# Weight-sum pipeline on the GpSimd queue: copies and accumulating additions of the quarter sums, their slots, semaphores and place in the head loop

A Trainium2 kernel in raw Bass, reviewed for correctness before it was run.

## The reference

~~~python
import jax, jax.numpy as jnp
from jax import lax
import numpy as np
D_MODEL = 1024
BATCH = 1
SEQ = 512
DEPTH = 1
DEC_BATCH = 1
DEC_SEQ = 32
PAST_LEN = 256
CHUNK = 64
POOL_WIDTH = 512
POOL_GROUPS = 4
POOL_GROUP_DIM = POOL_WIDTH // POOL_GROUPS
POOL_WINDOWS = (2, 4, 8, 16)
POOL_STATE = max(POOL_WINDOWS) - 1
SB_HEADS = 8
SB_HEAD_DIM = 64
SB_WIDTH = SB_HEADS * SB_HEAD_DIM
Q_BLOCK = 128
D_FF = 4 * D_MODEL
PLE_DIM = 256
IN_WIDTH = POOL_WIDTH + 3 * SB_WIDTH + 2 * D_MODEL
EPS = 1e-6
kernel_name = "stickbreak_pool_hybrid_step"
def rms_norm(x, g):
    xf = x.astype(jnp.float32)
    y = xf * lax.rsqrt(jnp.mean(xf * xf, axis=-1, keepdims=True) + EPS)
    return (y * g.astype(jnp.float32)).astype(x.dtype)
def multiscale_pool(u_hist, u, w_grp, scale):
    B, P, _ = u_hist.shape
    T = u.shape[1]
    full = jnp.concatenate([u_hist, u], axis=1)
    cs = jnp.cumsum(full.astype(jnp.float32), axis=1)
    cs = jnp.pad(cs, ((0, 0), (1, 0), (0, 0)))
    cs = cs.reshape(B, P + T + 1, POOL_GROUPS, POOL_GROUP_DIM)
    windows = jnp.array(POOL_WINDOWS, dtype=jnp.int32)
    end = P + 1 + jnp.arange(T, dtype=jnp.int32)
    start = jnp.maximum(end[:, None] - windows[None, :], 0)
    count = (end[:, None] - start).astype(jnp.float32)
    g_idx = jnp.arange(POOL_GROUPS, dtype=jnp.int32)
    cs_end = cs[:, end]
    cs_start = cs[:, start, g_idx[None, :]]
    mean = (cs_end - cs_start) / count[None, :, :, None]
    u4 = u.reshape(B, T, POOL_GROUPS, POOL_GROUP_DIM)
    y = (mean - u4.astype(jnp.float32)).astype(u.dtype)
    y = jnp.einsum('btgc,gcd->btgd', y, w_grp).reshape(B, T, POOL_WIDTH) * scale
    new_state = full[:, -POOL_STATE:]
    return y, new_state
def stick_breaking_block(q, k, v, q_pos, k_pos):
    z = jnp.einsum('bqhd,bkhd->bhqk', q.astype(jnp.float32), k.astype(jnp.float32)) * (SB_HEAD_DIM ** -0.5)
    causal = k_pos[None, :] < q_pos[:, None]
    log_not = jnp.where(causal, jax.nn.log_sigmoid(-z), 0.0)
    suffix = lax.cumsum(log_not, axis=3, reverse=True) - log_not
    a = jnp.where(causal, jnp.exp(jax.nn.log_sigmoid(z) + suffix), 0.0)
    o = jnp.einsum('bhqk,bkhd->bqhd', a, v.astype(jnp.float32))
    return o.astype(v.dtype)
def stick_breaking_prompt(q, k, v):
    B, T, H, Dh = q.shape
    nb = T // Q_BLOCK
    k_pos = jnp.arange(T, dtype=jnp.int32)
    qb = q.reshape(B, nb, Q_BLOCK, H, Dh).transpose(1, 0, 2, 3, 4)
    pos_b = k_pos.reshape(nb, Q_BLOCK)
    ob = lax.map(lambda args: stick_breaking_block(args[0], k, v, args[1], k_pos), (qb, pos_b))
    return ob.transpose(1, 0, 2, 3, 4).reshape(B, T, H, Dh)
def layer(x, p, pool_hist, k_hist, v_hist, is_prompt,
          g_mix, w_in, b_gate, w_pool_grp, pool_scale, w_pool_up, w_sb_up, w_out,
          g_mlp, w_up, w_down, g_ple, w_ple_gate, w_ple_proj):
    B, T, _ = x.shape
    P = k_hist.shape[1]
    xn = rms_norm(x, g_mix)
    h = xn @ w_in
    u, q, k, v, gates = jnp.split(
        h, [POOL_WIDTH, POOL_WIDTH + SB_WIDTH, POOL_WIDTH + 2 * SB_WIDTH, POOL_WIDTH + 3 * SB_WIDTH], axis=-1)
    gates = jax.nn.sigmoid((gates + b_gate).astype(jnp.float32)).astype(x.dtype)
    gate_a, gate_b = jnp.split(gates, 2, axis=-1)
    y_pool, pool_new = multiscale_pool(pool_hist, u, w_pool_grp, pool_scale)
    q = q.reshape(B, T, SB_HEADS, SB_HEAD_DIM)
    k = k.reshape(B, T, SB_HEADS, SB_HEAD_DIM)
    v = v.reshape(B, T, SB_HEADS, SB_HEAD_DIM)
    if is_prompt:
        o = stick_breaking_prompt(q, k, v)
    else:
        k_all = jnp.concatenate([k_hist, k], axis=1)
        v_all = jnp.concatenate([v_hist, v], axis=1)
        k_pos = jnp.arange(P + T, dtype=jnp.int32)
        q_pos = P + jnp.arange(T, dtype=jnp.int32)
        o = stick_breaking_block(q, k_all, v_all, q_pos, k_pos)
    y_sb = o.reshape(B, T, SB_WIDTH)
    merged = gate_a * (y_pool @ w_pool_up) + gate_b * (y_sb @ w_sb_up)
    x = x + merged @ w_out
    x = x + jnp.square(jax.nn.relu(rms_norm(x, g_mlp) @ w_up)) @ w_down
    x = x + jax.nn.sigmoid(rms_norm(x, g_ple) @ w_ple_gate) * (p @ w_ple_proj)
    return x, k, v, pool_new
def setup_inputs(seed: int = 0) -> dict:
    key = jax.random.key(seed)
    ks = jax.random.split(key, 24)
    f32 = jnp.float32
    def nrm(k, shape, scale):
        return jax.random.normal(k, shape, f32) * scale
    return {
        "x_prompt": nrm(ks[0], (BATCH, SEQ, D_MODEL), 1.0),
        "x_sample": nrm(ks[1], (DEC_BATCH, DEC_SEQ, D_MODEL), 1.0),
        "cache_k": nrm(ks[2], (DEPTH, DEC_BATCH, PAST_LEN, SB_HEADS, SB_HEAD_DIM), 1.0),
        "cache_v": nrm(ks[3], (DEPTH, DEC_BATCH, PAST_LEN, SB_HEADS, SB_HEAD_DIM), 1.0),
        "state_pool": nrm(ks[4], (DEPTH, DEC_BATCH, POOL_STATE, POOL_WIDTH), 1.0),
        "p_prompt": nrm(ks[5], (DEPTH, BATCH, SEQ, PLE_DIM), 1.0),
        "p_sample": nrm(ks[6], (DEPTH, DEC_BATCH, DEC_SEQ, PLE_DIM), 1.0),
        "g_mix": 1.0 + nrm(ks[7], (DEPTH, D_MODEL), 0.05),
        "w_in": nrm(ks[8], (DEPTH, D_MODEL, IN_WIDTH), D_MODEL ** -0.5),
        "b_gate": nrm(ks[9], (DEPTH, 2 * D_MODEL), 0.1),
        "w_pool_grp": nrm(ks[10], (DEPTH, POOL_GROUPS, POOL_GROUP_DIM, POOL_GROUP_DIM), POOL_GROUP_DIM ** -0.5),
        "pool_scale": 1.0 + nrm(ks[11], (DEPTH, POOL_WIDTH), 0.1),
        "w_pool_up": nrm(ks[12], (DEPTH, POOL_WIDTH, D_MODEL), POOL_WIDTH ** -0.5),
        "w_sb_up": nrm(ks[13], (DEPTH, SB_WIDTH, D_MODEL), SB_WIDTH ** -0.5),
        "w_out": nrm(ks[14], (DEPTH, D_MODEL, D_MODEL), D_MODEL ** -0.5),
        "g_mlp": 1.0 + nrm(ks[15], (DEPTH, D_MODEL), 0.05),
        "w_up": nrm(ks[16], (DEPTH, D_MODEL, D_FF), D_MODEL ** -0.5),
        "w_down": nrm(ks[17], (DEPTH, D_FF, D_MODEL), D_FF ** -0.5),
        "g_ple": 1.0 + nrm(ks[18], (DEPTH, D_MODEL), 0.05),
        "w_ple_gate": nrm(ks[19], (DEPTH, D_MODEL, D_MODEL), D_MODEL ** -0.5),
        "w_ple_proj": nrm(ks[20], (DEPTH, PLE_DIM, D_MODEL), PLE_DIM ** -0.5),
        "g_final": 1.0 + nrm(ks[21], (D_MODEL,), 0.05),
    }
def reference(x_prompt, x_sample, cache_k, cache_v, state_pool, p_prompt, p_sample,
              g_mix, w_in, b_gate, w_pool_grp, pool_scale, w_pool_up, w_sb_up, w_out,
              g_mlp, w_up, w_down, g_ple, w_ple_gate, w_ple_proj, g_final):
    xp, xs = x_prompt, x_sample
    empty_pool = jnp.zeros((xp.shape[0], 0, POOL_WIDTH), xp.dtype)
    empty_kv = jnp.zeros((xp.shape[0], 0, SB_HEADS, SB_HEAD_DIM), xp.dtype)
    kp_l, vp_l, pp_l, ks_l, vs_l, ps_l = [], [], [], [], [], []
    for d in range(DEPTH):
        weights = (g_mix[d], w_in[d], b_gate[d], w_pool_grp[d], pool_scale[d], w_pool_up[d], w_sb_up[d],
                   w_out[d], g_mlp[d], w_up[d], w_down[d], g_ple[d], w_ple_gate[d], w_ple_proj[d])
        xp, kp, vp, pp = layer(xp, p_prompt[d], empty_pool, empty_kv, empty_kv, True, *weights)
        xs, ksm, vsm, psm = layer(xs, p_sample[d], state_pool[d], cache_k[d], cache_v[d], False, *weights)
        kp_l.append(kp); vp_l.append(vp); pp_l.append(pp)
        ks_l.append(ksm); vs_l.append(vsm); ps_l.append(psm)
    y_prompt = rms_norm(xp, g_final)
    y_sample = rms_norm(xs, g_final)
    k_prompt = jnp.stack(kp_l); v_prompt = jnp.stack(vp_l); pool_prompt = jnp.stack(pp_l)
    k_sample = jnp.stack(ks_l); v_sample = jnp.stack(vs_l); pool_sample = jnp.stack(ps_l)
    return (y_prompt, y_sample, k_prompt, v_prompt, pool_prompt, k_sample, v_sample, pool_sample)
_drawn_inputs = setup_inputs
def setup_inputs(seed=0):
    import zlib
    import numpy as np
    out = dict(_drawn_inputs(seed))
    spreads = {}
    factors = {'b_gate': 2.691, 'g_ple': 23.213}
    for name, (base, spread) in spreads.items():
        noise = np.random.default_rng([zlib.crc32(name.encode()), seed]).standard_normal(out[name].shape)
        drawn = base * np.exp(spread * noise) if base else spread * noise
        out[name] = __import__('jax').numpy.asarray(drawn.astype(out[name].dtype))
    for name, factor in factors.items():
        out[name] = (out[name] * factor).astype(out[name].dtype)
    return out
~~~

## The kernel before

This version passed the check below.

Parts that the change does not touch are left out, as marked.

~~~python
from contextlib import ExitStack
import numpy as np
import concourse.bass as bass
from concourse import mybir
ALU = mybir.AluOpType
ACT = mybir.ActivationFunctionType
F32 = mybir.dt.float32
F32R = mybir.dt.float32r
P = 128
D_MODEL = 1024
SEQ = 512
DEC = 32
PAST = 256
TOK = SEQ + DEC
HALF = TOK // 2
HEADS = 8
DH = 64
PAIRS = HEADS * DH // P
GROUPS = 4
WINDOWS = (2, 4, 8, 16)
STATE = max(WINDOWS) - 1
D_FF = 4 * D_MODEL
PLE = 256
EPS = 1e-6
KT = D_MODEL // P
QB = SEQ // P
S1_PER = 8
T_MIX = PAIRS * S1_PER
T_OUT = T_MIX + KT
T_MLP = T_OUT + KT
CHUNKS = D_FF // D_MODEL
T_UP = 7
SEVENS = CHUNKS - 1
T_CHUNK = 4 * T_UP
T_PLE = T_MLP + SEVENS * T_CHUNK + 2 * T_UP + KT
N_TILES = T_PLE + 2 * (T_UP + 1)
W_RING = 4
RAW_RING = 2
AHEAD = W_RING - 1
N_GRP = (T_MIX - 1, T_MIX, T_MIX + 2, T_MIX + 3)
N_GATE = T_MIX + 1
N_MIX = T_MIX + GROUPS
N_VS = N_MIX + KT // 2
N_POOL = [N_MIX + m + (m >= KT // 2) for m in range(KT)]
N_ATT = N_MIX + KT + 1
N_OUT = N_ATT + KT
ORDER = (0, 4, 1, 5, 2, 6, 3, 7)
PROJ_ORDER = (0, 1, 4, 5, 2, 3, 6, 7)
POOL_LAST = (0, 1)
SIDES = ("A11", "S1", "S2", "S4", "S3", "A12", "A22")
NT1, B11, B21, B22, NT2, T3, T4 = range(7)
OPERAND = (B11, NT1, NT2, B22, T3, B21, T4)
IN_X = (True, False, True, False, True, False, True)
OPENS = (True, True, False, False, False, True, False)
BY_ACT = (True, True, True, False, False, False, False)
UP_GROUPS = 2 * CHUNKS
LOADS = SIDES
QUARTERS = ("A11", "A21", "A22", "A12")
RAW_BUFS = 6
SUMS = ("S1", "S2", "S3", "S4")
SUM_STEPS = ((("S1", "A21"), ("S3", "A21"), ("S2", "A11"), ("S4", "A12")), (("S1", "A22"), ("S3", "A11")),
             (("S2", "S1"),), (("S4", "S2"),))
SUM_GROUPS = tuple((what, 2 * c + e) for c in range(CHUNKS) for what in ("up", "dn") if what == "up" or c < SEVENS
                   for e in range(2)) + (("ple", 0), ("ple", 1))
SUM_PAD = 16
X_QUARTER = {"A11": (0, 0), "S1": (1, 1), "S2": (0, 1), "S4": (0, 1), "S3": (1, 1), "A12": (0, 0), "A22": (1, 0)}
HI_ORDER = ("hi B22", "sq B22", "hi B11", "sq B11", "sq B12", "hi B21", "sq B21", "hi NT1", "hi T3", "hi NT2", "hi T4")
T_ORDER = ("NT1", "T3", "NT2", "T4")
LO_ORDER = ("B22", "B11", "NT1", "B21", "NT2", "T3", "T4")
def nth_hi(g, what):
    return len(HI_ORDER) * g + HI_ORDER.index(what) + 1
def nth_t(g, what):
    return len(T_ORDER) * g + T_ORDER.index(what) + 1
def nth_lo(g, what):
    return len(LO_ORDER) * g + LO_ORDER.index(what) + 1
def stage_results():
    seq = [(("out", q), result_slot(N_OUT + q), False) for q in range(KT)]
# ... lines 78 to 97 left out
LAST_ORDER = ([("ple", 1, s) for s in range(5)] + [("pj", 1, 0), ("pj", 1, 1), ("ple", 1, 5), ("pj", 0, 0),
              ("stat3", 1), ("ple", 1, 6), ("pj", 0, 1), ("stat3", 0)])
LAST_STEPS = 2
PLE_PLACE = ((0, 1, 2, 3, 4, 5, 6, 7), (0, 1, 2, 3, 4, 6, 7, 5))
# ... lines 102 to 127 left out
STAGED_LOADS = staged_loads()
LOAD = {name: n for n, name in enumerate(STAGED_LOADS)}
# ... lines 130 to 146 left out
Z_OFF = (0, 512, 1024, 896)
Z_LEN = tuple(SEQ - P * b for b in range(QB))
Z_COLS = sum(Z_LEN)
ZS = HEADS * DEC
PADW = STATE + SEQ + STATE + DEC
U_PROMPT = STATE
U_STATE = STATE + SEQ
U_SAMPLE = U_STATE + STATE
LOG_EXP = "natural_log_exp_and_others"
SIGMOID = "sigmoid_and_others"
# ... lines 157 to 185 left out
STAGED = stage_results()
NTH = {name: N_OUT + i for i, (name, _, _) in enumerate(STAGED)}
N_END = N_OUT + len(STAGED)
# ... lines 189 to 194 left out
def hybrid_step_kernel(nc, w_tiles, x_t, p_t, ck_t, cv, state_t, w_grp, vecs,
                       y_t, k_t, v_t, pool_t):
    sums_t = nc.dram_tensor("sums_t", (len(SUMS) * len(SUM_GROUPS), P, KT * P + SUM_PAD), F32, kind="Internal").ap()
    sums_t = sums_t[:, :, 0:KT * P]
    ctx = ExitStack()
    with ctx:
        def sb(name, shape, dt=F32):
            return ctx.enter_context(nc.sbuf_tensor(name, shape, dt))
        def sem(name):
            return ctx.enter_context(nc.semaphore(name))
# ... lines 205 to 220 left out
        MIXER, ATTEND = 4 * KT * TOK * 4, 4 * (GROUPS * PADW + PAIRS * TOK + 2 * PAIRS * PAST + 2 * TOK
                                               + 2 * PAIRS * DEC + PAIRS * DEC + SEQ + 2 * P)
        rest = ctx.enter_context(nc.sbuf_tensor("rest", [P, (MIXER + ATTEND) // 4], F32))
# ... lines 224 to 256 left out
        psum = ctx.enter_context(nc.psum_tensor("psum", [P, 8, 512], F32))
# ... lines 258 to 279 left out
        GOF = KT * TOK - GROUPS * P
        SOF = GOF - Z_COLS
        QOF, QLO, VOF = 0, 2 * SEQ, 3 * SEQ
        KOF, MOF = 0, 2 * TOK
        assert VOF + 2 * QB * P <= SOF and 2 * SEQ <= MOF and MOF + 2 * TOK <= SOF
        v_parts = b_hi[:, VOF:VOF + 2 * QB * P].rearrange("p (b n d) -> p b n d", b=QB, d=DH)
        V_HI, V_LO = slice(0, 4, 3), slice(1, 3)
# ... lines 287 to 304 left out
        B_PLACE = {"B11": 0, "B21": 1, "B22": 2, "T3": 3}
        T_HI = {("NT1", 0): 1, ("NT1", 1): 2, ("NT2", 0): 3, ("NT2", 1): 4, ("T4", 0): 5, ("T4", 1): 6}
        T_LO = {("NT1", 0): ev_r[:, 0, :], ("NT1", 1): ev_r[:, 1, :], ("NT2", 0): ev_r[:, 2, :],
                ("NT2", 1): work_r[:, 0, :], ("T4", 0): work_r[:, 1, :], ("T4", 1): t_more[:, 0, :]}
        def operand(part, name, e):
            if name in B_PLACE:
                c = (2 * B_PLACE[name] + e) * TOK
                return (b_hi, b_lo)[part][:, c:c + TOK]
            return T_LO[(name, e)] if part else t_more[:, T_HI[(name, e)], :]
        def x_quarter(side, e):
            half, i = X_QUARTER[side]
            return xt[:, 4 * half + 2 * e:4 * half + 2 * e + 2, i * HALF:(i + 1) * HALF]
        H_PLACE = {"B11": (0, 0), "B12": (0, 1), "B21": (1, 0), "B22": (1, 1),
                   "NT1": (0, 0), "T3": (0, 1), "NT2": (1, 1), "T4": (1, 0)}
        def raw_at(n):
            return (n + RAW_RING) % RAW_BUFS
        def raw_buf(n):
            b = raw_at(n)
            return raw[:, b, :] if b < RAW_RING else raw_more[:, b - RAW_RING, :]
        def slot(n):
            return psum[:, 2 * slot_of(n):2 * slot_of(n) + 2, 0:HALF]
        def made(g, half, token_half):
            h = h_two if g == UP_GROUPS + 1 else h_of
            return h[:, half, :, token_half * HALF:(token_half + 1) * HALF]
        def hidden(name):
            half, i = H_PLACE[name]
            return h_of[:, half, :, i * HALF:(i + 1) * HALF]
        def made_half(g, half):
            h = h_two if g == UP_GROUPS + 1 else h_of
            return h[:, half, :, :].rearrange("p n t -> p (n t)")
        first_sums = psum[:, 0:4, HALF:HALF + HALF // 2]
        rn_ps = psum[:, 2, 0:HALF]
        def tokens(i):
            return slice(i * HALF, (i + 1) * HALF)
        def last_x(half, i):
            return xt[:, 4 * half + 2:4 * half + 4, tokens(i)]
        LAST_QUARTERS = ((0, 1), (1, 1), (0, 0), (1, 0))
        BY_DVE = (4, 2, 6)
        XG_LAST = {(4, 1): 4, (4, 0): 8, (2, 1): 10, (6, 1): 12, (2, 0): 14, (6, 0): 16}
        rn_twice = rn[:, :].unsqueeze(1).broadcast_to([P, 2, TOK])
        taken = sem("taken")
        x_in = [sem(f"x_in{k}") for k in range(KT)]
        vec_in = sem("vec_in")
        grp_in = sem("grp_in")
        past_in = sem("past_in")
        state_in = sem("state_in")
        half_in = [sem("half_in0"), sem("half_in1"), sem("half_in2")]
        half_hi_done = sem("half_hi_done")
        half_lo_done = sem("half_lo_done")
        raw_in = [sem(f"raw_in{s}") for s in range(RAW_BUFS)]
        sums_in = sem("sums_in")
        ohi_done = sem("ohi_done")
        olo_done = sem("olo_done")
        sum_done = sem("sum_done")
        copied = sem("copied")
        xg_done = sem("xg_done")
        t_done = sem("t_done")
        uhi_done = sem("uhi_done")
        ulo_done = sem("ulo_done")
        rel_done = sem("rel_done")
        whi_done = sem("whi_done")
        wlo_done = sem("wlo_done")
        full = sem("full")
        const_made = sem("const_made")
        base_made = sem("base_made")
        ones_made = sem("ones_made")
        xhi_done = sem("xhi_done")
        xlo_done = sem("xlo_done")
        pool_own = sem("pool_own")
        sq_done = sem("sq_done")
        sq_added = sem("sq_added")
        stat0 = sem("stat0")
        var_done = sem("var_done")
        u_begun = sem("u_begun")
        log_done = sem("log_done")
        root_done = sem("root_done")
        dve_own = sem("dve_own")
        act_own = sem("act_own")
        qkhi_done = sem("qkhi_done")
        qklo_done = sem("qklo_done")
        vt_done = sem("vt_done")
        vhi_done = sem("vhi_done")
        vlo_done = sem("vlo_done")
        kv_out = [sem("k_out"), sem("v_out")]
        z_done = sem("z_done")
        ln_done = sem("ln_done")
        sp_done = sem("sp_done")
        spm_done = sem("spm_done")
        shi_done = sem("shi_done")
        slo_done = sem("slo_done")
        later_part = sem("later_part")
        later_done = sem("later_done")
        laterhi_done = sem("laterhi_done")
        c_done = sem("c_done")
        prob_done = sem("prob_done")
        pm_done = sem("pm_done")
        phi_done = sem("phi_done")
# ... lines 402 to 404 left out
        y_done = sem("y_done")
        mean_done = sem("mean_done")
        mhi_done = sem("mhi_done")
        mlo_done = sem("mlo_done")
        ghi_done = sem("ghi_done")
        glo_done = sem("glo_done")
        ybhi_done = sem("ybhi_done")
        yblo_done = sem("yblo_done")
        sig_done = sem("sig_done")
        mix_done = sem("mix_done")
        bhi_done = sem("bhi_done")
        blo_done = sem("blo_done")
        res_done = sem("res_done")
        hhi_done = sem("hhi_done")
        hlo_done = sem("hlo_done")
        pt_done = sem("pt_done")
        ptlo_done = sem("ptlo_done")
        psig_done = sem("psig_done")
        rn_done = sem("rn_done")
        rn_copied = sem("rn_copied")
        xg_last = sem("xg_last")
        fin_done = sem("fin_done")
        fin_pool = sem("fin_pool")
        out_done = sem("out_done")
        pool_out = sem("pool_out")
        def raw_count(n):
            b = raw_at(n)
            return 16 * ((n + RAW_RING) // RAW_BUFS + (T_MLP // RAW_RING - 1 + b if b < RAW_RING else 1))
        def source(t):
            if t < T_PLE:
                c, j = divmod(t - T_MLP, T_CHUNK)
                if j >= 2 * T_UP:
                    j -= 2 * T_UP
                    n = LOAD[("dn", c, j // 2, j % 2) if c < SEVENS else ("down", c, j)]
                    return raw_buf(n), (raw_in[raw_at(n)], raw_count(n))
                g, side = 2 * c + j // T_UP, SIDES[j % T_UP]
            else:
                g, j = divmod(t - T_PLE, T_UP + 1)
                j = PLE_PLACE[g].index(j)
                if j == T_UP:
                    n = LOAD[("proj", g)]
                    return raw_buf(n), (raw_in[raw_at(n)], raw_count(n))
                g, side = UP_GROUPS + g, SIDES[j]
            n = LOAD[(g, side)]
            return raw_buf(n), (raw_in[raw_at(n)], raw_count(n))
        def sum_slot(k):
            return [(i, k - i) for i in range(max(0, k - len(SUM_STEPS) + 1), min(k + 1, len(SUM_GROUPS)))]
        def sums_made(k):
            return 16 * sum(len(SUM_STEPS[step]) for j in range(k + 1) for _, step in sum_slot(j))
        block = ctx.enter_context(nc.Block())
        N_CONST = STATE + 1 + 7
        REL_LAST = {(0, 1): 2 * (UP_GROUPS + 1) + 1, (1, 1): 2 * (UP_GROUPS + 1) + 2, (0, 0): 2 * (UP_GROUPS + 1) + 3}
        N_WARM = 13
        @block.sync
        def _(sp):
            first = (("w", 0), ("x", 0), ("w", 2), ("x", 1), ("x", 2), ("x", 3), ("w", 1), ("x", 4), ("w", 3),
                     ("x", 5), ("x", 6), ("x", 7))
            for what, n in first:
                if what == "x":
                    sp.dma_start(xt[:, n, :], x_t[n, :, :]).then_inc(x_in[n], 16)
                else:
                    t, part = n // 2, slice(n % 2 * D_MODEL // 2, (n % 2 + 1) * D_MODEL // 2)
                    sp.dma_start(raw[:, t, part], w_tiles[t, :, part]).then_inc(half_in[n] if n < 3 else raw_in[1], 16)
            with sp.Fori(1, T_OUT // RAW_RING + 1) as r:
                for s in range(RAW_RING):
                    sp.wait_ge(wlo_done, r * RAW_RING + (s - RAW_RING + 1))
                    sp.dma_start(raw[:, s, :], w_tiles[r * RAW_RING + s, :, :]).then_inc(raw_in[s], 16)
            def wait_free(n):
                if n < RAW_BUFS - RAW_RING:
                    sp.wait_ge(yblo_done, 2)
                elif n < RAW_BUFS:
                    sp.wait_ge(wlo_done, T_MLP - RAW_RING + raw_at(n) + 1)
                else:
                    name = STAGED_LOADS[n - RAW_BUFS]
                    if name[0] == "dn":
                        sp.wait_ge(wlo_done, t_dn(*name[1:]) + 1)
                    elif name[0] == "down":
                        sp.wait_ge(wlo_done, t_down(name[1], name[2]) + 1)
                    elif name[0] == "p":
                        sp.wait_ge(ptlo_done, name[1] + 1)
                    elif name[0] == "proj":
                        sp.wait_ge(wlo_done, t_ple(name[1], T_UP) + 1)
                    else:
                        g, what = name
                        sp.wait_ge(wlo_done, t_group(g, SIDES.index(what)) + 1)
            def staged(n):
                name = STAGED_LOADS[n]
                wait_free(n)
                group, what = group_side(name) or (None, None)
                if what in SUMS:
                    nth = SUM_GROUPS.index(group)
                    sp.wait_ge(sums_in, sums_made(nth + len(SUM_STEPS) - 1))
                    sp.dma_start(raw_buf(n), sums_t[len(SUMS) * nth + SUMS.index(what), :, :])\
                        .then_inc(raw_in[raw_at(n)], 16)
                elif name[0] == "p":
# ... lines 500 to 502 left out
            for j, t in enumerate(range(T_OUT + RAW_RING, T_MLP)):
                sp.wait_ge(wlo_done, t - RAW_RING + 1)
                sp.dma_start(raw[:, t % RAW_RING, :], w_tiles[t, :, :]).then_inc(raw_in[t % RAW_RING], 16)
                for n in range(2 * j, min(2 * j + 2, RAW_BUFS - RAW_RING)):
                    staged(n)
            for n in range(RAW_BUFS - RAW_RING, len(STAGED_LOADS)):
                staged(n)
            for nth, i in enumerate((1, 0)):
                for m in (4, 2, 0, 6) if nth else (0, 4, 2, 6):
                    if m == 0:
                        sp.wait_ge(fin_pool, 2 * nth + 2)
                    else:
                        sp.wait_ge(fin_done, len(BY_DVE) * nth + BY_DVE.index(m) + 1)
                    for two in range(2):
                        sp.dma_start(y_t[m + two, :, tokens(i)], xt[:, m + two, tokens(i)]).then_inc(out_done, 16)
            sp.wait_ge(out_done, 16 * 2 * KT)
        @block.gpsimd
        def _(pool):
# ... lines 521 to 529 left out
            for hh in range(2):
                pool.memset(q_low[hh].bitcast(F32), 0.0).then_inc(const_made, 1)
            pool.memset(upad[:, :, 0:STATE], 0.0).then_inc(const_made, 1)
            pool.wait_ge(base_made, 3)
            pool.affine_select(out=ident[:, :], in_=ident[:, :], compare_op=ALU.not_equal, fill=1.0,
                               base=0, pattern=[[-1, P]], channel_multiplier=1).then_inc(const_made, 1)
            pool.affine_select(out=negtri[:, :], in_=work[:, 0:P], compare_op=ALU.is_ge, fill=0.0,
                               base=0, pattern=[[-1, P]], channel_multiplier=1).then_inc(const_made, 1)
            pool_own_count = [0]
            def link(ins):
                pool_own_count[0] += 1
                ins.then_inc(pool_own, 1)
                pool.wait_ge(pool_own, pool_own_count[0])
            def window_sums(g):
                pool.wait_ge(taken, 4 + g * S1_PER)
                if g == 0:
                    pool.wait_ge(state_in, 16)
                u = upad[:, g, :]
                pool.dma_start(pool_t[0, :, g, :], u[:, U_STATE - STATE:U_STATE]).then_inc(pool_out, 16)
                pool.dma_start(pool_t[1, :, g, :], u[:, PADW - STATE:PADW]).then_inc(pool_out, 16)
                src, lo, reach = u, 0, 1
                for level in range(WINDOWS[g].bit_length() - 1):
                    dst = window[level % 2]
                    link(pool.tensor_tensor(dst[:, lo + reach:PADW], src[:, lo + reach:PADW],
                                            src[:, lo:PADW - reach], ALU.add))
                    src, lo, reach = dst, lo + reach, 2 * reach
                return src
            def window_mean(g, src):
                w, u = WINDOWS[g], upad[:, g, :]
                early = src[:, U_PROMPT:U_PROMPT + w]
                full_sum, mean = src[:, U_PROMPT + w:PADW], src[:, U_PROMPT:PADW]
                pool.tensor_scalar(full_sum, full_sum, 1.0 / w, None, ALU.mult)
                link(pool.tensor_tensor(early, early, invc[:, 0:w], ALU.mult))
                pool.wait_ge(pool_out, 32 * (g + 1))
                pool.tensor_tensor(u[:, U_PROMPT:PADW], mean, u[:, U_PROMPT:PADW], ALU.subtract)\
                    .then_inc(mean_done, 1)
            def mask_diagonals(done):
                for b in range(QB):
                    d = work[:, Z_OFF[b]:Z_OFF[b] + P]
                    pool.affine_select(out=d, in_=d, compare_op=ALU.is_gt, fill=0.0,
                                       base=0, pattern=[[1, P]], channel_multiplier=-1).then_inc(done, 1)
            def sum_tile(i, what):
                if what in SUMS:
                    return sums_t[len(SUMS) * i + SUMS.index(what), :, :]
                return w_tiles[quarter_tile(*SUM_GROUPS[i], what), :, :]
            def sum_copies(k):
                if 0 < k:
                    pool.wait_ge(sums_in, sums_made(k - 1))
                for i, step in sum_slot(k):
                    if step == 0:
                        for what, of in SUM_STEPS[0]:
                            pool.dma_start(sum_tile(i, what), sum_tile(i, of)).then_inc(sums_in, 16)
            def sum_additions(k):
                for i, step in sum_slot(k):
                    if step:
                        for what, of in SUM_STEPS[step]:
                            pool.dma_start(sum_tile(i, what), sum_tile(i, of), accum_op=ALU.add).then_inc(sums_in, 16)
            for g in range(HEADS):
                pool.wait_ge(sp_done, g + 1)
                mask_diagonals(spm_done)
                if g % 2 == 0:
                    sums = window_sums(g // 2)
                if g == HEADS - 2:
                    window_mean(g // 2, sums)
                pool.wait_ge(prob_done, g + 1)
                mask_diagonals(pm_done)
                sum_copies(g)
                sum_additions(g)
                if g % 2 == 0 and g != HEADS - 2:
                    window_mean(g // 2, sums)
            new = work_s2.rearrange("p (h q) -> p h q", h=HEADS)
            for ready, done in ((sp_done, spm_done), (prob_done, pm_done)):
                pool.wait_ge(ready, HEADS + 1)
                pool.affine_select(out=new, in_=new, compare_op=ALU.is_gt, fill=0.0,
                                   base=0, pattern=[[0, HEADS], [1, DEC]], channel_multiplier=-1).then_inc(done, 1)
            paces = [(0, 0), (N_ATT, N_ATT + KT // 2), (N_OUT, N_OUT + KT // 2)]
            for c in range(CHUNKS):
                second = [NTH[("dn", c, s, 0)] for s in (0, 4)] if c < SEVENS else [NTH[("down", c, q)] for q in (0, 4)]
                paces += [(NTH[("up", 2 * c, 0)], NTH[("up", 2 * c + 1, 0)]), tuple(second)]
            for k, (copies, additions) in enumerate(paces, HEADS):
                if copies:
                    pool.wait_ge(full, copies)
                sum_copies(k)
                if copies:
                    pool.wait_ge(full, additions)
                sum_additions(k)
            pool.wait_ge(xg_last, 6)
            for nth, i in enumerate((1, 0)):
                pool.wait_ge(rn_done, nth + 1)
                if nth:
                    pool.wait_ge(fin_done, len(BY_DVE) + 1)
                for m in POOL_LAST:
                    x = xt[:, m, tokens(i)]
                    pool.tensor_tensor(x, x, rn[:, tokens(i)], ALU.mult).then_inc(fin_pool, 1)
        @block.scalar
        def _(act):
            act.dma_start(vec[:, :], vecs).then_inc(vec_in, 16)
            def split(t, i=0, per=0, left=None):
                if left is None:
                    left = results_by(t - W_RING)
                s = t % W_RING
                act.wait_ge(raw_in[t % RAW_RING], 16 * (t // RAW_RING + t % RAW_RING) + i * (16 * per // RAW_RING))
                if left is not None:
                    act.wait_ge(full, left + i * per)
                act.activation(w_hi[:, s, :, :].rearrange("p k c -> p (k c)"), raw[:, t % RAW_RING, :],
                               ACT.Copy).then_inc(whi_done, 1)
            def hi(t):
                src, landed = source(t)
                act.wait_ge(*landed)
                act.wait_ge(full, results_by(t - W_RING))
                act.activation(w_hi[:, t % W_RING, :, :].rearrange("p k c -> p (k c)"), src, ACT.Copy)\
                   .then_inc(whi_done, 1)
            def ahead(t):
# ... lines 643 to 822 left out
            def operand_hi(nth, q, g):
                m, j = ORDER[q], ORDER[q] % 4
                of = 3 * (KT // 2 * nth + j)
                if m < 4:
                    if j:
                        act.wait_ge(ulo_done, of)
                    act.activation(parts[:, P_B11:P_B12 + 1, :], halves(xt[:, m, :]), ACT.Copy, scale=g[:, m:m + 1])\
                       .then_inc(xg_done, 1)
                    act.wait_ge(t_done, of + 1)
                    act.activation(u_hi[:, NT1:B11 + 1, j, :], parts[:, P_NT1:P_B11 + 1, :], ACT.Copy)\
                       .then_inc(uhi_done, 1)
                else:
                    act.activation(parts[:, P_B21:P_B22 + 1, :], halves(xt[:, m, :]), ACT.Copy, scale=g[:, m:m + 1])\
                       .then_inc(xg_done, 1)
                    act.wait_ge(t_done, of + 2)
                    act.activation(u_hi[:, B21:NT2 + 1, j, :], parts[:, P_B21:P_NT2 + 1, :], ACT.Copy)\
                       .then_inc(uhi_done, 1)
                    act.wait_ge(t_done, of + 3)
                    act.activation(u_hi[:, T3:T4 + 1, j, :], parts[:, P_T3:P_T4 + 1, :], ACT.Copy)\
                       .then_inc(uhi_done, 1)
# ... lines 843 to 867 left out
            FIRST_HIDDEN = 2 * SEVENS
# ... lines 869 to 874 left out
            def square_hi(g, name):
                act.activation(two_tiles(operand(0, name, g % 2)), hidden(name), ACT.Square).then_inc(ohi_done, 1)
                for of in ("B11", "B12") if name == "B11" else (name,):
                    act.activation(hidden(of), hidden(of), ACT.Square).then_inc(ohi_done, 1)
            def sum_hi(g, name):
                act.wait_ge(sum_done, nth_t(g, name))
# ... lines 881 to 1052 left out
        def _(pe):
# ... lines 1054 to 1061 left out
            def dense(base, s, ks, acts, ready=None, weights_ready=None, opens=True, closes=True, at=cols, aside=None):
                for q, (k, wk) in enumerate(ks):
# ... lines 1064 to 1074 left out
                    for h in range(2):
                        mm = pe.matmul(base[:, h, :], w_lo[:, s, wk, :],
                                       at(hi, k, h * HALF, (h + 1) * HALF),
                                       start=False, stop=(closes and q == len(ks) - 1), skip_group_check=True)
                    if aside is not None:
                        aside(q)
# ... lines 1081 to 1083 left out
            ALL = [(k, k) for k in range(KT)]
            A = (a_hi, a_lo)
            B = (b_hi, b_lo)
# ... lines 1087 to 1367 left out
            NAME = {B11: "B11", NT1: "NT1", NT2: "NT2", B22: "B22", T3: "T3", B21: "B21", T4: "T4"}
# ... lines 1369 to 1436 left out
            def last_sums(i):
# ... lines 1438 to 1441 left out
                for half in range(2 - 2 * i):
                    q = made(UP_GROUPS + 1, half, i)
                    squares += [(q[:, two, :], KT // 2 + LAST_QUARTERS.index((half, i)) + 1) for two in range(2)]
                for k, (of, nth) in enumerate(squares):
                    if nth == KT:
                        pe.wait_ge(sq_done, 3 * KT + KT // 2 + 3 + k - (len(squares) - 2) + 1)
                    elif nth:
                        pe.wait_ge(sq_done, 3 * KT + nth)
                    mm = pe.matmul(slot(n)[:, 0, :], negone[:, :].bitcast(F32), of, start=(k == 0),
                                   stop=(k == len(squares) - 1), skip_group_check=True)
                mm.then_inc(full, 1)
            group_of("ple", 0, t_ple(0, 0), 3 * KT // 2, "stat2", 3 * KT)
# ... lines 1454 to 1465 left out
        def _(dve):
# ... lines 1467 to 1488 left out
            def add_square(k, n0):
# ... lines 1490 to 1492 left out
                if k == 1:
                    dve.tensor_tensor(acc, ev[:, 1, 0:TOK], ev[:, 2, 0:TOK], ALU.add).then_inc(sq_added, 2)
                else:
                    dve.wait_ge(sq_added, n0 + k)
                    dve.tensor_tensor(acc, acc, ev[:, 1 + k % 2, 0:TOK], ALU.add).then_inc(sq_added, 1)
            def variance(sums, signal, parts=2):
                dve.tensor_scalar(var.rearrange("p (a c) -> p a c", a=parts), sums, -1.0 / D_MODEL, EPS, ALU.mult,
                                  ALU.add).then_inc(signal, 1)
            def root_step(nth):
                dve.wait_ge(root_done, nth)
                r, t = ev[:, 1, 0:TOK], ev[:, 2, 0:TOK]
                link(dve.scalar_tensor_tensor(out=t, in0=r, scalar=-0.5, in1=r, op0=ALU.mult, op1=ALU.mult))
                link(dve.tensor_tensor(t, t, var, ALU.mult))
                ins = dve.scalar_tensor_tensor(out=rn[:, :], in0=t, scalar=1.5, in1=r, op0=ALU.add, op1=ALU.mult)
                if nth == 4:
                    ins.then_inc(rn_done, 1)
# ... lines 1509 to 1547 left out
            def stick(hh, i):
                g = 2 * i + hh
                dve.wait_ge(ln_done, g + 1)
                dve.scalar_tensor_tensor(out=work[:, :], in0=z_ps, scalar=0.0, in1=work[:, :],
                                         op0=ALU.max, op1=ALU.add).then_inc(sp_done, 1)
            def stick_later(hh, i):
                g = 2 * i + hh
                one, two, three = (work[:, Z_OFF[b]:Z_OFF[b] + Z_LEN[b]] for b in (1, 2, 3))
                dve.wait_ge(spm_done, g * QB + QB)
                dve.tensor_tensor(later[:, 2 * P:3 * P], two[:, P:2 * P], three, ALU.add).then_inc(later_part, 1)
                dve.tensor_tensor(later[:, 0:P], one[:, P:2 * P], two[:, 0:P], ALU.add)
                dve.wait_ge(later_part, g + 1)
                dve.tensor_tensor(later[:, P:2 * P], one[:, 2 * P:3 * P], later[:, 2 * P:3 * P], ALU.add)\
                   .then_inc(later_done, 1)
            def stick_lo(hh, i):
# ... lines 1563 to 1570 left out
            def head_out(hh, i):
# ... lines 1572 to 1574 left out
                dve.wait_ge(y_part, 2 * i + hh + 1)
                dve.tensor_tensor(ysb[r, i, 0:SEQ], o_ps[r, :], ysb[r, i, 0:SEQ], ALU.add).then_inc(y_done, 1)
            def gate(jj, i):
                j = 4 + jj
# ... lines 1579 to 1740 left out
            dve.wait_ge(ln_done, HEADS + 1)
            dve.scalar_tensor_tensor(out=work_s, in0=zs_ps, scalar=0.0, in1=work_s, op0=ALU.max, op1=ALU.add)
            dve.scalar_tensor_tensor(out=work_s2, in0=zs2_ps, scalar=0.0, in1=work_s2,
                                     op0=ALU.max, op1=ALU.add).then_inc(sp_done, 1)
            gated(N_POOL[4], 4, 5)
            heads_lo(1, slice(0, SEQ))
# ... lines 1747 to 1756 left out
            for m in range(KT):
# ... lines 1758 to 1760 left out
                dve.wait_ge(taken, N_ATT + m + 1)
                dve.tensor_tensor(gates[:, m, :], gates[:, m, :], gates[:, KT + m, :], ALU.add)\
                   .then_inc(mix_done, 1)
                dve.wait_ge(bhi_done, m + 1)
                dve.tensor_tensor(cols(b_lo, m), gates[:, m, :], cols(b_hi, m), ALU.subtract)\
                   .then_inc(blo_done, 1)
            def add_residual(n, m):
                dve.wait_ge(full, n + 1)
                dve.tensor_tensor(halves(xt[:, m, :]), slot(n), halves(xt[:, m, :]), ALU.add).then_inc(taken, 1)
            def operand_lo(nth, q, t):
                m, j = ORDER[q], ORDER[q] % 4
                of = 3 * (KT // 2 * nth + j)
                def low(first, last, at, made):
                    dve.wait_ge(uhi_done, made)
# ... lines 1775 to 1779 left out
                if m < 4:
                    dve.tensor_tensor(parts[:, P_NT1, :], parts[:, P_B11, :], parts[:, P_B12, :], ALU.subtract)\
                       .then_inc(t_done, 1)
                    if q:
                        add_square(q - 1, (nth + 1) * KT)
                    low(NT1, B11, P_NT1, of + 1)
                else:
                    dve.scalar_tensor_tensor(out=parts[:, P_NT2, :], in0=parts[:, P_B22, :], scalar=-1.0,
                                             in1=parts[:, P_NT1, :], op0=ALU.mult, op1=ALU.subtract)\
                       .then_inc(t_done, 1)
                    link(dve.tensor_tensor(parts[:, P_T3, :], parts[:, P_B22, :], parts[:, P_B12, :], ALU.subtract))
                    dve.wait_ge(t_done, of + 2)
                    dve.scalar_tensor_tensor(out=parts[:, P_T4, :], in0=parts[:, P_NT2, :], scalar=-1.0,
                                             in1=parts[:, P_B21, :], op0=ALU.mult, op1=ALU.subtract)\
                       .then_inc(t_done, 1)
                    if q < KT - 1:
                        add_square(q - 1, (nth + 1) * KT)
                    low(B21, NT2, P_B21, of + 2)
                    low(T3, T4, P_T3, of + 3)
                if q == KT - 1:
                    add_square(q - 1, (nth + 1) * KT)
# ... lines 1801 to 1805 left out
            def add_quarter(g, n, s):
# ... lines 1807 to 1810 left out
                dve.wait_ge(full, n + 1)
                dve.tensor_tensor(c, c, slot(n), ALU.add).then_inc(taken, 1)
            rn_of = [rn[:, i * HALF:(i + 1) * HALF].unsqueeze(1).broadcast_to([P, 2, HALF]) for i in range(2)]
            def scaled_first(g):
# ... lines 1815 to 1817 left out
                if g < UP_GROUPS:
                    dve.scalar_tensor_tensor(out=h[:, 0, :, :], in0=h[:, 0, :, :], scalar=0.0, in1=rn_twice,
                                             op0=ALU.max, op1=ALU.mult).then_inc(rel_done, 1)
                else:
                    dve.tensor_tensor(h[:, 0, :, :], h[:, 0, :, :], rn_twice, ALU.mult).then_inc(rel_done, 1)
            def scaled_second(g, side):
                stage = "up" if g < UP_GROUPS else "ple"
                n = NTH[(stage, g % UP_GROUPS, SIDES.index(side))]
                relu = (0.0, ALU.min) if g < UP_GROUPS else (-1.0, ALU.mult)
                if side == "S3":
                    c, i = made(g, 1, 1), 1
# ... lines 1829 to 1836 left out
            FIRST_HIDDEN = 2 * SEVENS
# ... lines 1838 to 1862 left out
            def second_taken(c, s, e):
# ... lines 1864 to 1868 left out
                dve.wait_ge(full, n + 1)
                dve.tensor_tensor(x, x, slot(n), ALU.subtract if X_QUARTER[side][0] else ALU.add).then_inc(taken, 1)
            def statistics(name):
                dve.wait_ge(full, NTH[(name,)] + 1)
# ... lines 1873 to 1950 left out
            def embedded(q):
# ... lines 1952 to 1956 left out
                dve.wait_ge(taken, taken_count(n))
                dve.tensor_tensor(xt[:, m, :], xt[:, m, :], h, ALU.add).then_inc(res_done, 1)
            for s in range(T_UP):
                ahead(t_ple(0, s))
# ... lines 1961 to 1981 left out
            def gated_quarter(half, i):
# ... lines 1983 to 1987 left out
                dve.wait_ge(taken, taken_count(n))
                dve.tensor_tensor(last_x(half, i), last_x(half, i), h, ALU.add).then_inc(res_done, 1)
            def half_rms(nth, i, between=None):
                n, r, t = NTH[("stat3", i)], ev[:, 1, tokens(i)], ev[:, 2, tokens(i)]
                dve.wait_ge(log_done, nth)
                dve.wait_ge(full, n + 1)
                dve.tensor_scalar(var[:, tokens(i)], slot(n)[:, 0, :], -1.0 / D_MODEL, EPS, ALU.mult, ALU.add)\
                   .then_inc(taken, 1)
                dve.wait_ge(root_done, nth)
# ... lines 1997 to 2000 left out
                link(dve.tensor_tensor(t, t, var[:, tokens(i)], ALU.mult))
                dve.scalar_tensor_tensor(out=rn[:, tokens(i)], in0=t, scalar=1.5, in1=r, op0=ALU.add, op1=ALU.mult)\
                   .then_inc(rn_done, 1)
            def finished(m, i, factor):
# ... lines 2005 to 2020 left out
            two, other = made(UP_GROUPS + 1, 0, 1), made(UP_GROUPS + 1, 1, 1)
            link(dve.tensor_tensor(two, two, other, ALU.add))
            add_quarter(UP_GROUPS + 1, NTH[("ple", 1, 5)], 5)
            scaled_quarter("A12")
            link(dve.tensor_tensor(acc[:, tokens(1)], acc[:, tokens(1)], two[:, 0, :], ALU.add))
            dve.tensor_tensor(acc[:, tokens(1)], acc[:, tokens(1)], two[:, 1, :], ALU.add).then_inc(sq_added, 1)
            gated_quarter(0, 0)
            half_rms(4, 1, lambda: scaled_second(UP_GROUPS + 1, "A22"))
# ... lines 2029 to 2033 left out
            for k in range(2):
                x = last_x(1, 0)[:, k, :]
                dve.tensor_tensor(x, x, h[:, k, :], ALU.add).then_inc(res_done, 1)
            dve.wait_ge(res_done, KT // 2 + 5)
            dve.wait_ge(rn_done, 1)
# ... lines 2039 to 2046 left out
_SHAPES = [("y_t", (KT, P, TOK)), ("k_t", (PAIRS, P, TOK)), ("v_t", (PAIRS, P, TOK)),
           ("pool_t", (2, P, GROUPS, STATE))]
def kernel(x_prompt, x_sample, cache_k, cache_v, state_pool, p_prompt, p_sample,
# ... lines 2050 to 2066 left out
    W = HEADS * DH
# ... lines 2068 to 2113 left out
    ins = [nc.dram_tensor(n, a.shape, F32, kind="ExternalInput").ap() for n, a in arrays.items()]
    outs = [nc.dram_tensor(n, s, F32, kind="ExternalOutput").ap() for n, s in _SHAPES]
# ... lines 2116 to 2125 left out
~~~

## The change

The quarter sums S1 to S4 of each weight group are built in DRAM by four copies followed by three rounds of accumulating DMAs. The change separates the two kinds of work: copies signal the new `sums_begun`, additions keep `sums_in`, and `sum_slot` now lists additions only. Copies write fresh tiles, so they no longer wait for earlier additions. In the head loop they are issued before the wait on `prob_done`, so they run while the probabilities are being made, and each round of additions waits for the copies of earlier slots.

~~~diff
--- before.py
+++ after.py
@@ -351,8 +351,9 @@
         half_in = [sem("half_in0"), sem("half_in1"), sem("half_in2")]
         half_hi_done = sem("half_hi_done")
         half_lo_done = sem("half_lo_done")
         raw_in = [sem(f"raw_in{s}") for s in range(RAW_BUFS)]
+        sums_begun = sem("sums_begun")
         sums_in = sem("sums_in")
         ohi_done = sem("ohi_done")
         olo_done = sem("olo_done")
         sum_done = sem("sum_done")
@@ -447,9 +448,9 @@
                 g, side = UP_GROUPS + g, SIDES[j]
             n = LOAD[(g, side)]
             return raw_buf(n), (raw_in[raw_at(n)], raw_count(n))
         def sum_slot(k):
-            return [(i, k - i) for i in range(max(0, k - len(SUM_STEPS) + 1), min(k + 1, len(SUM_GROUPS)))]
+            return [(i, k - i) for i in range(max(0, k - len(SUM_STEPS) + 1), min(k, len(SUM_GROUPS)))]
         def sums_made(k):
             return 16 * sum(len(SUM_STEPS[step]) for j in range(k + 1) for _, step in sum_slot(j))
         block = ctx.enter_context(nc.Block())
         N_CONST = STATE + 1 + 7
@@ -572,29 +573,29 @@
                 if what in SUMS:
                     return sums_t[len(SUMS) * i + SUMS.index(what), :, :]
                 return w_tiles[quarter_tile(*SUM_GROUPS[i], what), :, :]
             def sum_copies(k):
+                if k < len(SUM_GROUPS):
+                    for what, of in SUM_STEPS[0]:
+                        pool.dma_start(sum_tile(k, what), sum_tile(k, of)).then_inc(sums_begun, 16)
+            def sum_additions(k):
                 if 0 < k:
+                    pool.wait_ge(sums_begun, 16 * len(SUM_STEPS[0]) * min(k, len(SUM_GROUPS)))
+                if 1 < k:
                     pool.wait_ge(sums_in, sums_made(k - 1))
                 for i, step in sum_slot(k):
-                    if step == 0:
-                        for what, of in SUM_STEPS[0]:
-                            pool.dma_start(sum_tile(i, what), sum_tile(i, of)).then_inc(sums_in, 16)
-            def sum_additions(k):
-                for i, step in sum_slot(k):
-                    if step:
-                        for what, of in SUM_STEPS[step]:
-                            pool.dma_start(sum_tile(i, what), sum_tile(i, of), accum_op=ALU.add).then_inc(sums_in, 16)
+                    for what, of in SUM_STEPS[step]:
+                        pool.dma_start(sum_tile(i, what), sum_tile(i, of), accum_op=ALU.add).then_inc(sums_in, 16)
             for g in range(HEADS):
                 pool.wait_ge(sp_done, g + 1)
                 mask_diagonals(spm_done)
                 if g % 2 == 0:
                     sums = window_sums(g // 2)
                 if g == HEADS - 2:
                     window_mean(g // 2, sums)
+                sum_copies(g)
                 pool.wait_ge(prob_done, g + 1)
                 mask_diagonals(pm_done)
-                sum_copies(g)
                 sum_additions(g)
                 if g % 2 == 0 and g != HEADS - 2:
                     window_mean(g // 2, sums)
             new = work_s2.rearrange("p (h q) -> p h q", h=HEADS)
~~~

## The check

The check is the build for the chip, then a run in the instruction-level simulator with its race detector on. The run must end, and the outputs must be finite and agree with the reference within bounds. The ways it can end:

A. it passes
B. a data race: two accesses to the same memory (SBUF, PSUM or DRAM) that nothing orders, a PSUM bank conflict among them
C. a semaphore race: a wait that different increments can meet, or an increment or clear that is not ordered with a wait and can change what the wait sees
D. deadlock or hang: instructions wait on each other for ever, whether the build finds the cycle, the simulator stops, or the run times out
E. NaN or inf turns up in an output or on the way
F. wrong values: finite, but they differ from the reference by more than the check allows
G. a read of memory that was never written or still holds another tile's data, or an access out of bounds
H. the build refuses the kernel: no space, an operand or instruction that the hardware rules do not allow, or a check of the builder such as low-precision accumulation
I. the chip stops the program with an error

## The review, before the run

**Slot arithmetic.** There are 16 groups: 8 up, 6 dn and 2 ple. `sum_slot(k)` now ends at `min(k, len(SUM_GROUPS))`, so the step `k - i` runs over 1, 2 and 3 only. Slots run from 0 to 18: eight in the head loop and eleven in `paces`. Group 15 therefore copies in slot 15 and receives its last addition in slot 18. Nothing is dropped or repeated.

**`sums_in`.** Only additions raise it, and `sums_made` counts only additions. Slot k's additions are issued after `pool.wait_ge(sums_in, sums_made(k - 1))`, which is the total issued up to then. Skipping this wait at k = 1 is right, because `sums_made(0)` is 0. The sync engine's `sums_made(nth + len(SUM_STEPS) - 1)` covers group nth's step 3. Slot nth + 4 cannot add to the count until that same total has been reached, so this wait is exact.

**Data order within a group.** S1 and S3 are copied and then added to in step 1. S2 takes S1 in step 2, and S4 takes S2 in step 3. Steps 2 and 3 are ordered by `sums_in`. For group 0, step 1 is ordered after the copies only by `sums_begun`. Each group has its own four tiles in `sums_t`, so an early copy overwrites nothing still in use.

**`sums_begun`.** This is the place that deserves the least trust. `sum_copies(k)` issues four DMAs, each adding 16, with no wait. `sum_additions(k)` then waits for `16 * len(SUM_STEPS[0]) * min(k, len(SUM_GROUPS))`, which is 64k. By then the copies of slots 0 to k have been issued, which is worth 64(k + 1).

- At g = 0, four copies are issued (64 in all) and `sum_additions(0)` does nothing.
- At g = 1, four more are issued (128 in all), then comes `wait_ge(sums_begun, 64)`.
- No wait between the two batches shows that the first has landed. `sp_done`, `prob_done`, `taken` and `pool_out` say nothing about these copies.
- The 64 can therefore come from group 0's four copies, or from three of them and one of group 1, or from partial counts of several.

The Trainium skill's "DMA: Bandwidth & Descriptors" says that a DMA's engines finish independently, and that two DMAs in flight on one semaphore can fill each other's count. It also says that sharing a queue does not order completion. So the wait does not prove that group 0 is copied before `S1 += A22` and `S3 += A11` go out on those tiles.

The same arithmetic, 64(k + 1) issued against 64k waited for, holds for every k from 1 to 15. From k = 16 no further copies are issued, so 1024 is the exact total.

The old code did not have this. Its `sum_copies` waited for everything issued earlier before it issued more. The rest of the kernel keeps the same discipline: one `x_in[k]` per tile, one `raw_in` per ring buffer, and Pool's waits on `pool_out` at its running total.

In simulated time the older copies have probably landed, since much of a head's work lies between the batches. Values would then come out right, and a detector looking at orderings would be the one to object. The fault is first in the semaphore; the unordered copy and accumulate on S1 follows from it.

**Deadlock.** `sum_copies` no longer waits at all. Every count that `sum_additions` waits for has been issued earlier on the same engine. The `full` waits in `paces` are unchanged.

**Bounds and dtypes.** `sum_copies` is guarded by `k < len(SUM_GROUPS)`, so `SUM_GROUPS[k]` stays in range. All transfers are fp32 DRAM to DRAM, and the accumulates stay on GpSimd, where that feature lives.

**PSUM, SBUF and numerics.** These are untouched. The sums are formed by the same operations in the same order within each group.

**A sound form.** Two `sums_begun` semaphores used by parity of k, with each batch reissued only after its predecessor on that semaphore was waited for, would keep the overlap. Waiting for the earlier total before issuing the next copies would also do.

A 0.14, B 0.08, C 0.72, D 0.02, E 0.005, F 0.015, G 0.01, H 0.005, I 0.005.

Forecast: C

## The result

The version failed with a semaphore race.

~~~text
SemaphoreRace: Pool (I-536) waits for semaphore $124 sums_begun >= 64, which can be met by Pool (I-507) (incremented it to 16), Pool (I-508) (incremented it to 32), Pool (I-509) (incremented it to 48), Pool (I-510) (incremented it to 64) and also by Pool (I-526) (incremented it to 80), Pool (I-527) (incremented it to 96), Pool (I-528) (incremented it to 112), Pool (I-529) (incremented it to 128): on hardware the wait may pass after either.
~~~

## The repair

A later version passed the same check. Against the failing version:

~~~diff
--- before.py
+++ after.py
@@ -346,19 +346,19 @@
         x_in = [sem(f"x_in{k}") for k in range(KT)]
         vec_in = sem("vec_in")
         grp_in = sem("grp_in")
         past_in = sem("past_in")
         state_in = sem("state_in")
         half_in = [sem("half_in0"), sem("half_in1"), sem("half_in2")]
         half_hi_done = sem("half_hi_done")
         half_lo_done = sem("half_lo_done")
         raw_in = [sem(f"raw_in{s}") for s in range(RAW_BUFS)]
-        sums_begun = sem("sums_begun")
+        sums_begun = [sem("sums_begun0"), sem("sums_begun1")]
         sums_in = sem("sums_in")
         ohi_done = sem("ohi_done")
         olo_done = sem("olo_done")
         sum_done = sem("sum_done")
         copied = sem("copied")
         xg_done = sem("xg_done")
         t_done = sem("t_done")
         uhi_done = sem("uhi_done")
         ulo_done = sem("ulo_done")
@@ -570,22 +570,22 @@
                     pool.affine_select(out=d, in_=d, compare_op=ALU.is_gt, fill=0.0,
                                        base=0, pattern=[[1, P]], channel_multiplier=-1).then_inc(done, 1)
             def sum_tile(i, what):
                 if what in SUMS:
                     return sums_t[len(SUMS) * i + SUMS.index(what), :, :]
                 return w_tiles[quarter_tile(*SUM_GROUPS[i], what), :, :]
             def sum_copies(k):
                 if k < len(SUM_GROUPS):
                     for what, of in SUM_STEPS[0]:
-                        pool.dma_start(sum_tile(k, what), sum_tile(k, of)).then_inc(sums_begun, 16)
+                        pool.dma_start(sum_tile(k, what), sum_tile(k, of)).then_inc(sums_begun[k % 2], 16)
             def sum_additions(k):
-                if 0 < k:
-                    pool.wait_ge(sums_begun, 16 * len(SUM_STEPS[0]) * min(k, len(SUM_GROUPS)))
+                if 0 < k <= len(SUM_GROUPS):
+                    pool.wait_ge(sums_begun[(k - 1) % 2], 16 * len(SUM_STEPS[0]) * ((k - 1) // 2 + 1))
                 if 1 < k:
                     pool.wait_ge(sums_in, sums_made(k - 1))
                 for i, step in sum_slot(k):
                     for what, of in SUM_STEPS[step]:
                         pool.dma_start(sum_tile(i, what), sum_tile(i, of), accum_op=ALU.add).then_inc(sums_in, 16)
             for g in range(HEADS):
                 pool.wait_ge(sp_done, g + 1)
                 mask_diagonals(spm_done)
                 if g % 2 == 0:
~~~

## Why

**The lines.** The change gives all copies one semaphore:

`pool.dma_start(sum_tile(k, what), sum_tile(k, of)).then_inc(sums_begun, 16)`

and waits on it for an earlier total than the one already issued:

`pool.wait_ge(sums_begun, 16 * len(SUM_STEPS[0]) * min(k, len(SUM_GROUPS)))`

**The arithmetic.** `SUM_STEPS[0]` has four copies, so each call of `sum_copies` is worth 64. In the head loop `sum_copies(g)` stands before `sum_additions(g)`.

- Trip g = 0 issues four copies, which bring the count to 16, 32, 48 and 64. `sum_additions(0)` skips both waits, and `sum_slot(0)` is empty.
- Trip g = 1 issues four more, worth 80 to 128. Then `sum_additions(1)` waits for 16 * 4 * 1 = 64.

The threshold is 64k, so only k = 1 gives 64. The message therefore names this wait: I-507 to I-510 are the copies of trip 0, I-526 to I-529 those of trip 1, and I-536 is the wait in trip 1. The message shows the increments in issue order, but nothing makes the first four land before the next four. The skill's "DMA: Bandwidth & Descriptors" says that DMAs through one queue are not ordered in completion and that two in flight on one semaphore can fill each other's count. A count of 64 thus does not prove that group 0's copies have landed.

The additions behind the wait need exactly that proof. Slot 1 runs `("S1", "A22"), ("S3", "A11")` on tiles that group 0's copies may still be writing.

The old code had one semaphore too. Its `sum_copies` waited for `sums_made(k - 1)`, everything issued so far, before issuing more, so each wait stood at an exact total. The split removed that wait from in front of the copies.

**The repair.** Three edits work together. The declaration becomes a list of two semaphores. The copies raise `sums_begun[k % 2]`. The wait becomes `sums_begun[(k - 1) % 2]` for `16 * len(SUM_STEPS[0]) * ((k - 1) // 2 + 1)`.

At wait k, group k's copies may be in flight, but they count on the other semaphore. On the awaited one, the groups issued are k - 1, k - 3 and so on, which is (k - 1) // 2 + 1 groups and exactly the threshold. The next user of that semaphore is group k + 1, whose copies come after this wait in Pool's program. At k = 16 the wait is for 512 on semaphore 1, and the odd groups 1 to 15 give eight times 64.

The guard `if 0 < k <= len(SUM_GROUPS)` does not remove the race, but the new formula needs it. At k = 17 the threshold would be 576 on semaphore 0, whose eight groups give 512, and Pool would wait for ever (not run).

This is a cure, not a silenced check: every wait on `sums_begun` now proves that the copies it guards have landed, and copies of group k may still overlap the additions of earlier groups. The new end of `sum_slot`, the moved `sum_copies(g)` call and the `sums_in` wait stay as the change made them in the version that passed, so none of them had to be undone.

**Not settled.** The message names one wait. The waits for k = 2 to 15 also have 64(k + 1) issued against 64k, but no message shows a race at them. Whether the simulated values were right, or a data race on S1 would have been reported next, is not shown.

## On a chip

It could do harm on a chip: the wait could pass with part of a group 0 copy still to land, so the accumulate could add to stale bytes of S1 or S3, or the late copy could overwrite the sum. The hazard rests on the skill's "DMA: Bandwidth & Descriptors", which reports stale data seen on trn2 when DMAs in flight shared a semaphore. How often the timing would allow it here, with a head's work between the batches, nothing shown tells.

## The review in hindsight

The forecast was right. The deciding step compared what is waited for with what has been issued: "`sum_additions(k)` then waits for `16 * len(SUM_STEPS[0]) * min(k, len(SUM_GROUPS))`, which is 64k. By then the copies of slots 0 to k have been issued, which is worth 64(k + 1)." The bullets for g = 0 and g = 1 then gave the 64, the 128 and the wait for 64 that the tool printed.

The review also checked that no other wait closed the gap, contrasted it with the old code's wait at the running total, and proposed the two-semaphore form that the repair uses. Its remark that "Values would then come out right" was a guess about simulated time, and no run bears on it.

## What to carry to other kernels

When a change lets DMAs be issued before the previous batch on the same semaphore has been waited for, compare each wait's threshold with the total that can have been issued before the wait passes. If that is more than is waited for, the later batch can help to meet the wait, even on one queue. Give overlapping batches separate semaphores, for instance by parity, with each reused only after a wait at its full total, and check the last trips for a threshold that no increment reaches.
